# A change to a kernel

A Trainium2 kernel in Tile. Each change is traced through the code before it is run; then its result is given, and at the end why.

## The inputs

From the reference program:

~~~python
D_MODEL = 2048
BATCH = 1
SEQ = 512
DEPTH = 1
PLE_DIM = 256
HG_HEADS = 8
HG_DK = 128
HG_DV = 128
HG_WIDTH = HG_HEADS * HG_DK
HG_CHUNK = 64
MLA_HEADS = 8
MLA_NOPE = 128
MLA_ROPE = 64
MLA_V = 128
MLA_Q_LORA = 512
MLA_KV_LORA = 512
MLA_QK = MLA_NOPE + MLA_ROPE
ROPE_THETA = 10000.0
ATTN_BLOCK = 128
PEER_HEADS = 8
PEER_NKEYS = 128
PEER_N = PEER_NKEYS * PEER_NKEYS
PEER_QDIM = 256
PEER_TOPK = 16
PEER_BLOCK = 128
IN_SIZES = (HG_WIDTH, HG_WIDTH, HG_WIDTH, HG_WIDTH,
            MLA_Q_LORA, MLA_KV_LORA, MLA_ROPE, D_MODEL, D_MODEL)
IN_WIDTH = 4 * HG_WIDTH + MLA_Q_LORA + MLA_KV_LORA + MLA_ROPE + 2 * D_MODEL
NORM_EPS = 1e-6
MASK_VALUE = -1e30
kernel_name = "hybrid_hgrn2_mla_peer_block"
_drawn_inputs = setup_inputs
def setup_inputs(seed: int = 0) -> dict:
    key = jax.random.key(seed)
    ks = jax.random.split(key, 24)
    f32 = jnp.float32
    def nrm(k, shape, scale):
        return jax.random.normal(k, shape, f32) * scale
    def gain(k, shape):
        return 1.0 + 0.05 * jax.random.normal(k, shape, f32)
    L, D = DEPTH, D_MODEL
    return {
        "x": nrm(ks[0], (BATCH, SEQ, D), 1.0),
        "p": nrm(ks[1], (DEPTH, BATCH, SEQ, PLE_DIM), 1.0),
        "positions": jnp.broadcast_to(jnp.arange(SEQ, dtype=jnp.int32), (BATCH, SEQ)),
        "norm_mix": gain(ks[2], (L, D)),
        "w_in": nrm(ks[3], (L, D, IN_WIDTH), D ** -0.5),
        "lb_logits": nrm(ks[4], (DEPTH + 1, HG_WIDTH), 0.5),
        "hg_norm": gain(ks[5], (L, HG_WIDTH)),
        "mla_q_norm": gain(ks[6], (L, MLA_Q_LORA)),
        "mla_kv_norm": gain(ks[7], (L, MLA_KV_LORA)),
        "w_uq": nrm(ks[8], (L, MLA_Q_LORA, MLA_HEADS * MLA_QK), MLA_Q_LORA ** -0.5),
        "w_ukv": nrm(ks[9], (L, MLA_KV_LORA, MLA_HEADS * (MLA_NOPE + MLA_V)), MLA_KV_LORA ** -0.5),
        "w_a": nrm(ks[10], (L, HG_WIDTH, D), HG_WIDTH ** -0.5),
        "w_b": nrm(ks[11], (L, MLA_HEADS * MLA_V, D), (MLA_HEADS * MLA_V) ** -0.5),
        "w_o": nrm(ks[12], (L, D, D), D ** -0.5),
        "norm_ffn": gain(ks[13], (L, D)),
        "peer_wq": nrm(ks[14], (L, D, PEER_HEADS * PEER_QDIM), D ** -0.5),
        "peer_k1": nrm(ks[15], (L, PEER_NKEYS, PEER_QDIM // 2), (PEER_QDIM // 2) ** -0.5),
        "peer_k2": nrm(ks[16], (L, PEER_NKEYS, PEER_QDIM // 2), (PEER_QDIM // 2) ** -0.5),
        "peer_u": nrm(ks[17], (L, PEER_N, D), D ** -0.5),
        "peer_v": nrm(ks[18], (L, PEER_N, D), PEER_HEADS ** -0.5),
        "norm_ple": gain(ks[19], (L, D)),
        "w_pg": nrm(ks[20], (L, D, D), D ** -0.5),
        "w_pe": nrm(ks[21], (L, PLE_DIM, D), PLE_DIM ** -0.5),
        "norm_final": gain(ks[22], (D,)),
    }
def setup_inputs(seed=0):
    import zlib
    import numpy as np
    out = dict(_drawn_inputs(seed))
    spreads = {}
    factors = {'mla_q_norm': 5.445,
     'mla_kv_norm': 4.662,
     'norm_ple': 95.568,
     'hg_norm': 6.267,
     'norm_ffn': 3.33}
    for name, (base, spread) in spreads.items():
        noise = np.random.default_rng([zlib.crc32(name.encode()), seed]).standard_normal(out[name].shape)
        drawn = base * np.exp(spread * noise) if base else spread * noise
        out[name] = __import__('jax').numpy.asarray(drawn.astype(out[name].dtype))
    for name, factor in factors.items():
        out[name] = (out[name] * factor).astype(out[name].dtype)
    return out
~~~

## The kernel

This version passes the check below. Parts that the changes do not touch are left out, as marked.

~~~python
import math
from contextlib import ExitStack
import numpy as np
import concourse.bass as bass
import concourse.tile as tile
from concourse import mybir
from concourse._compat import with_exitstack
F32 = mybir.dt.float32
F32R = mybir.dt.float32r
U32 = mybir.dt.uint32
I32 = mybir.dt.int32
AF = mybir.ActivationFunctionType
OP = mybir.AluOpType
AX = mybir.AxisListType
PSUM = bass.MemoryType.PSUM
DRAM = bass.MemoryType.DRAM
T = 512
D = 2048
KT = 16
NA = 128
NB = T - NA
NJ = 8
RAW, SPLIT = 4, 4
TC = 32
EPS = 1e-6
NEG = -1e30
TWO_PI = 2.0 * math.pi
def _pieces(value, count, bits):
    out, rest = [], value
    for _ in range(count - 1):
        m, e = math.frexp(rest)
        p = math.ldexp(math.floor(m * 2 ** bits), e - bits)
        out.append(p)
        rest -= p
    out.append(float(np.float32(rest)))
    return out
@with_exitstack
def kernel_body(ctx: ExitStack, tc: tile.TileContext, a, dbg=None):
    nc = tc.nc
    dbg = dbg or {}
    V, S, G, TE = nc.vector, nc.scalar, nc.gpsimd, nc.tensor
    def flat(t):
        return t.rearrange("p a b -> p (a b)")
    const = ctx.enter_context(tc.tile_pool(name="const", bufs=1, side="left"))
    ws = ctx.enter_context(tc.tile_pool(name="ws", bufs=1, side="left"))
    tmp = ctx.enter_context(tc.tile_pool(name="tmp", bufs=2, side="left"))
    psA = ctx.enter_context(tc.tile_pool(name="psA", bufs=4, space=PSUM))
    psB = ctx.enter_context(tc.tile_pool(name="psB", bufs=4, space=PSUM))
    dram = ctx.enter_context(tc.tile_pool(name="dram", bufs=1, space=DRAM))
    def acc():
        return psA.tile([128, 512], F32, name="acc")
    def mx():
        return psB.tile([128, 512], F32, name="mx")
    def t2(name="t2", bufs=6):
        return tmp.tile([128, 512], F32, name="t2", bufs=bufs)
    class Ring:
        def __init__(self, pool, n, shape, dt, name):
            self.tiles = [pool.tile(shape, dt, name=f"{name}{i}") for i in range(n)]
            self.at = 0
        def __call__(self):
            t = self.tiles[self.at % len(self.tiles)]
            self.at += 1
            return t
    raws = Ring(ws, RAW, [128, 1024], F32, "raw")
    his = Ring(ws, SPLIT, [128, 1024], F32R, "hi")
    los = Ring(ws, SPLIT, [128, 1024], F32R, "lo")
    class Stream:
        def __init__(self, src, now=True):
            self.raw, self.parts = [], []
            for h in range(2):
                raw = raws()
                nc.sync.dma_start(raw, src[:, h * 1024:(h + 1) * 1024])
                self.raw.append(raw)
            if now:
                self.split()
        def split(self):
            for raw in self.raw:
                hi, lo = his(), los()
                S.activation(hi, raw, AF.Copy)
                V.tensor_tensor(lo, raw, hi.bitcast(F32), op=OP.subtract)
                self.parts.append((hi, lo))
        def part(self, i, n):
            w = 2048 // n
            h, o = divmod(i * w, 1024)
            hi, lo = self.parts[h]
            return hi[:, o:o + w], lo[:, o:o + w]
    class Ahead:
        def __init__(self, srcs):
            self.srcs = list(srcs)
            self.loaded, self.ready = [], []
            self.load()
            self.load()
            self.split()
        def load(self):
            if self.srcs:
                self.loaded.append(Stream(self.srcs.pop(0), now=False))
        def split(self):
            if self.loaded:
                w = self.loaded.pop(0)
                w.split()
                self.ready.append(w)
        def step(self):
            self.load()
            self.split()
            return self.ready.pop(0)
    def mm3(out, lh, ll, rh, rl, start, stop):
        TE.matmul(out, lhsT=lh, rhs=rh, start=start, stop=False)
        TE.matmul(out, lhsT=lh, rhs=rl, start=False, stop=False)
        TE.matmul(out, lhsT=ll, rhs=rh, start=False, stop=stop)
    def split(hi, lo, src, gain=None):
        if gain is None:
            S.activation(hi, src, AF.Copy)
            V.tensor_tensor(lo, src, hi.bitcast(F32), op=OP.subtract)
        else:
            S.activation(hi, src, AF.Copy, scale=gain)
            V.scalar_tensor_tensor(lo, src, gain, hi.bitcast(F32), op0=OP.mult, op1=OP.subtract)
    def cols_proj(src, xh, xl, kt=KT):
        w = Stream(src)
        ps = acc()
        for k in range(kt):
            mm3(ps, *w.part(k, kt), xh[:, k], xl[:, k], k == 0, k == kt - 1)
        return ps
    def rows_proj(srcs, blocks, before=None):
        ps = [acc() for _ in blocks]
# ... lines 125 to 136 left out
    def rstd_cols(ss, n, name):
        nb = ss.shape[-1]
        rc = tmp.tile([128, 4], F32, name=name, bufs=1)[:, :nb]
        m = tmp.tile([128, 4], F32, name="rc_m", bufs=1)[:, :nb]
        t = tmp.tile([128, 4], F32, name="rc_t", bufs=1)[:, :nb]
        S.activation(rc, ss, AF.Sqrt, scale=1.0 / n, bias=eps)
        V.tensor_scalar(m, ss, 1.0 / n, EPS, op0=OP.mult, op1=OP.add)
        V.reciprocal(rc, rc)
        V.tensor_tensor(t, m, rc, op=OP.mult)
        V.tensor_tensor(t, t, rc, op=OP.mult)
        V.tensor_scalar(t, t, -0.5, 1.5, op0=OP.mult, op1=OP.add)
        V.tensor_tensor(rc, rc, t, op=OP.mult)
        return rc
    def sums_over_features(sq):
        ps = mx()
        for b in range(4):
            TE.matmul(ps[:, b:b + 1], lhsT=sq[:, b * 128:(b + 1) * 128], rhs=ones[:, :1],
                      start=True, stop=True)
        return ps[:, :4]
    def rows_of(rc, out):
        nb = rc.shape[-1]
        dg = t2()[:, :nb * 128]
        for b in range(nb):
            V.tensor_scalar(dg[:, b * 128:(b + 1) * 128], ident, rc[:, b:b + 1], None, op0=OP.mult)
        ps = mx()[:, :nb * 128]
        TE.matmul(ps, lhsT=ones, rhs=dg, start=True, stop=True)
        S.activation(out, ps, AF.Copy)
        return out
    class SumSq:
        def __init__(self, acc=None):
            self.acc = tmp.tile([128, T], F32, name="sqacc", bufs=1) if acc is None else acc
            self.n = 0
        def add(self, x):
            if self.n == 0:
                S.activation(self.acc, x, AF.Square)
            else:
                s = t2()
                S.activation(s, x, AF.Square)
                V.tensor_tensor(self.acc, self.acc, s, op=OP.add)
            self.n += 1
    def dump(name, src):
        if name in dbg:
            nc.sync.dma_start(dbg[name], src)
    cst = const.tile([128, 770], F32, name="cst")
    nc.gpsimd.dma_start(cst, a["consts"])
    CM, M3, negmask = cst[:, 0:256], cst[:, 256:384], cst[:, 384:512]
    ident, iota, freq, sgn = cst[:, 512:640], cst[:, 640:768], cst[:, 768:769], cst[:, 769:770]
    tril = const.tile([128, 128], U32, name="tril")
    gains = const.tile([128, 80], F32, name="gains")
# ... lines 186 to 188 left out
    ones = const.tile([128, 128], F32, name="ones")
    V.memset(ones, 1.0)
    eps = const.tile([128, 1], F32, name="eps")
    V.memset(eps, EPS)
    V.tensor_copy(tril, CM[:, 128:256])
    ga_s = [dram.tile([128, T], F32, name=f"ga{i}") for i in range(16)]
    gb_s = [dram.tile([128, T], F32, name=f"gb{i}") for i in range(16)]
    oa_s = [dram.tile([128, T], F32, name=f"oa{i}") for i in range(8)]
    ob_s = [dram.tile([128, T], F32, name=f"ob{i}") for i in range(8)]
    x1_s = [dram.tile([128, T], F32, name=f"x1s{i}") for i in range(16)]
    sc_s = [dram.tile([128, 2048], F32, name=f"sc{i}") for i in range(4)]
    pe_s = [dram.tile([128, T], F32, name=f"pe{i}") for i in range(16)]
    z_s = dram.tile([128 // NJ, 128, NJ, NB], F32, name="z_s")
    G_s = dram.tile([NB // TC, 128, 128 * TC], F32, name="G_s")
    xpool = tc.alloc_tile_pool(name="xpool", bufs=1, side="right")
    xh = xpool.tile([128, KT, T], F32R, name="xh")
    xl = xpool.tile([128, KT, T], F32R, name="xl")
    def x_chunk(k):
        r = t2()
        nc.sync.dma_start(r, a["xT"][k])
        split(xh[:, k], xl[:, k], r, g_mix[:, k:k + 1])
    xblocks = [(xh[:, :, b * 128:(b + 1) * 128], xl[:, :, b * 128:(b + 1) * 128]) for b in range(4)]
    hg = tc.alloc_tile_pool(name="hg", bufs=1, side="left")
    ss = tmp.tile([128, 4], F32, name="ss", bufs=1)
    ss2 = tmp.tile([128, 2, 4], F32, name="ss2", bufs=1)
    def x_stats():
        for b in range(4):
            for h in range(2):
                xr = raws()
                nc.sync.dma_start(xr, a["x"][b * 128:(b + 1) * 128, h * 1024:(h + 1) * 1024])
                S.activation(xr, xr, AF.Square, accum_out=ss2[:, h, b:b + 1])
        V.tensor_tensor(ss, ss2[:, 0], ss2[:, 1], op=OP.add)
        rc = rstd_cols(ss, D, "rc_mix")
        rr = const.tile([128, T], F32, name="rr_mix")
        rows_of(rc, rr)
        return rc, rr
    def lower_bound(cs):
        lbt = hg.tile([128, 2, 512], F32, name="lbt")
# ... lines 227 to 234 left out
        V.tensor_tensor(e1, e0, e1, op=OP.add)
# ... lines 236 to 240 left out
    for i in range(2):
        t = hg.tile([128, 4, 128], F32, name=f"abuf{i}")
# ... lines 243 to 245 left out
    for hh in range(2):
# ... lines 247 to 252 left out
        g_t = hg.tile([128, 4, 512], F32, name="g_t")
        k_t = hg.tile([128, 4, 512], F32, name="k_t")
        v_t = hg.tile([128, 4, 512], F32, name="v_t")
        qT = hg.tile([128, 4, T], F32, name="qT")
        ogT = hg.tile([128, 4, T], F32, name="ogT")
# ... lines 258 to 265 left out
        for b in range(4):
            S.activation(v_t[:, b], ps_i[b], AF.Copy, scale=rc_mix[:, b:b + 1])
        for c in range(4):
            ps = cols_proj(a["w_q"][hh * 4 + c], xh, xl)
# ... lines 270 to 280 left out
        for h in range(4):
            hs = slice(h * 128, (h + 1) * 128)
            kT_ps = mx()
            for b in range(4):
                TE.transpose(kT_ps[:, b * 128:(b + 1) * 128], k_t[:, b, hs], ident)
            kT = hg.tile([128, T], F32, name="kT", bufs=4)
            S.activation(kT, kT_ps, AF.Copy)
            kTs.append(kT)
        for b in range(4):
            dps = mx()
            TE.matmul(dps, lhsT=M3, rhs=g_t[:, b], start=True, stop=True)
            e4 = t2()
            S.activation(e4, dps, AF.Exp)
            V.tensor_tensor(k_t[:, b], k_t[:, b], e4, op=OP.mult)
        for h in range(4):
            head = hh * 4 + h
            hs = slice(h * 128, (h + 1) * 128)
            e1 = hg.tile([128, 4, 128], F32, name="e1", bufs=2)
            e3 = hg.tile([128, 4, 128], F32, name="e3", bufs=1)
            qe = hg.tile([128, T], F32, name="qe", bufs=1)
            e2 = hg.tile([128, 4, 128], F32, name="e2", bufs=2)
            for bb in range(2):
                bps = mx().rearrange("p (b m t) -> p b m t", b=2, m=2)
                for b in range(2):
                    TE.matmul(bps[:, b], lhsT=g_t[:, bb * 2 + b, hs], rhs=CM, start=True, stop=True)
                o = slice(bb * 2, bb * 2 + 2)
                S.activation(e1[:, o], bps[:, :, 0], AF.Exp)
                S.activation(e2[:, o], bps[:, :, 0], AF.Exp, scale=-1.0)
                S.activation(e3[:, o], bps[:, :, 1], AF.Exp)
            qin, kin, eb = flat(e1), flat(e2), flat(e3)
            V.tensor_tensor(qin, qin, qT[:, h], op=OP.mult)
            V.tensor_tensor(kin, kin, kTs[h], op=OP.mult)
            V.tensor_tensor(qe, eb, qT[:, h], op=OP.mult)
            A_ps = mx()
            for b in range(4):
                bs = slice(b * 128, (b + 1) * 128)
                TE.matmul(A_ps[:, bs], lhsT=kin[:, bs], rhs=qin[:, bs], start=True, stop=True)
            ab = abuf[head % 2]
            for b in range(4):
                V.copy_predicated(ab[:, b], tril, A_ps[:, b * 128:(b + 1) * 128])
            states = [None]
            for n in range(7):
                dS = psB.tile([128, 512], F32, name="mx")
                r = slice((n % 2) * 64, (n % 2) * 64 + 64)
                TE.matmul(dS[:, :128], lhsT=k_t[r, n // 2, hs], rhs=v_t[r, n // 2, hs],
                          start=True, stop=True)
                st = hg.tile([128, 128], F32, name="st", bufs=10)
                if n == 0:
                    S.activation(st, dS[:, :128], AF.Copy)
                else:
                    V.scalar_tensor_tensor(st, states[-1], eb[:, n * 64 + 63:n * 64 + 64], dS[:, :128],
                                           op0=OP.mult, op1=OP.add)
                states.append(st)
            o_ps = mx()
            for b in range(4):
                bs = slice(b * 128, (b + 1) * 128)
                TE.matmul(o_ps[:, bs], lhsT=v_t[:, b, hs], rhs=ab[:, b], start=True, stop=False,
                          skip_group_check=True)
                for n in (2 * b, 2 * b + 1):
                    if n:
                        ns = slice(n * 64, n * 64 + 64)
                        TE.matmul(o_ps[:, ns], lhsT=states[n], rhs=qe[:, ns], start=False,
                                  stop=n == 2 * b + 1, skip_group_check=True)
            sq = t2()
            S.activation(sq, o_ps, AF.Square)
            ms = mx()
            TE.matmul(ms, lhsT=ones, rhs=sq, start=True, stop=True)
            S.activation(sq, ms, AF.Ln, scale=1.0 / 128, bias=eps)
            S.activation(sq, sq, AF.Exp, scale=-0.5)
            V.scalar_tensor_tensor(sq, o_ps, g_hg[:, head:head + 1], sq, op0=OP.mult, op1=OP.mult)
            V.tensor_tensor(sq, sq, ogT[:, h], op=OP.mult)
            nc.sync.dma_start(oa_s[head], sq)
            dump(f"oa{head}", sq)
    hg.release()
    def gate_proj(src, dst):
        ps = cols_proj(src, xh, xl)
        t = t2()
        V.tensor_tensor(t, ps, rr_mix, op=OP.mult)
        nc.sync.dma_start(dst, t)
    ml = tc.alloc_tile_pool(name="ml", bufs=1, side="left")
    lat = {}
    for name, src, gain in (("q", "w_mq", g_q), ("kv", "w_mkv", g_kv)):
        ch = ml.tile([128, 4, T], F32R, name=f"ch_{name}")
        cl = ml.tile([128, 4, T], F32R, name=f"cl_{name}")
        sq = SumSq()
        for c in range(4):
# ... lines 367 to 369 left out
            sq.add(t)
            split(ch[:, c], cl[:, c], t, gain[:, c:c + 1])
        rc = rstd_cols(sums_over_features(sq.acc), 512, f"rc_{name}")
        rr = ml.tile([128, T], F32, name=f"rr_{name}")
        rows_of(rc, rr)
        lat[name] = (ch, cl, rc, rr)
    cosT = ml.tile([128, T], F32, name="cosT")
    sinT = ml.tile([128, T], F32, name="sinT")
    pos_i = tmp.tile([128, T], I32, name="t2", bufs=6)
# ... lines 379 to 381 left out
    V.tensor_scalar(ang, ang, freq, None, op0=OP.mult)
# ... lines 383 to 388 left out
    S.activation(w, ang, AF.Sin, scale=0.5)
    V.tensor_tensor(w, w, w, op=OP.mult)
    V.tensor_scalar(cosT, w, -2.0, 1.0, op0=OP.mult, op1=OP.add)
    V.tensor_scalar(sinT, sinT, sgn, None, op0=OP.mult)
    dump("cosT", cosT)
    dump("sinT", sinT)
    krope = ml.tile([128, T], F32, name="krope")
    ps = cols_proj(a["w_kr"][0], xh, xl)
# ... lines 397 to 399 left out
    V.tensor_tensor(t, ps, t, op=OP.mult)
# ... lines 401 to 404 left out
    qh, ql, _, rr_q = lat["q"]
    vh, vl, rc_kv, rr_kv = lat["kv"]
    qscale = 1.0 / math.sqrt(192.0)
    V.tensor_scalar(rr_q, rr_q, qscale, None, op0=OP.mult)
    V.tensor_tensor(cosT, cosT, rr_q, op=OP.mult)
    V.tensor_tensor(sinT, sinT, rr_q, op=OP.mult)
    vblocks = [(vh[:, :, b * 128:(b + 1) * 128], vl[:, :, b * 128:(b + 1) * 128]) for b in range(4)]
    for hp in range(4):
        w = Stream(a["w_uq"][hp])
        def lat_cols(c, rh, rl):
            ps = acc()
            s = slice(c * 128, c * 128 + 128)
            for k in range(4):
                hi, lo = w.part(k, 4)
                mm3(ps, hi[:, s], lo[:, s], rh[:, k], rl[:, k], k == 0, k == 3)
            return ps
        qn = ml.tile([128, 2, T], F32, name="qn", bufs=2)
        qr = ml.tile([128, T], F32, name="qr", bufs=2)
        kn = ml.tile([128, 2, T], F32, name="kn", bufs=2)
        vv = ml.tile([128, 4, 256], F32, name="vv", bufs=2)
        for c in range(2):
            V.tensor_tensor(qn[:, c], lat_cols(c, qh, ql), rr_q, op=OP.mult)
        V.tensor_tensor(qr, lat_cols(2, qh, ql), cosT, op=OP.mult)
        t = t2()
        V.tensor_tensor(t, lat_cols(3, qh, ql), sinT, op=OP.mult)
        V.tensor_tensor(qr, qr, t, op=OP.add)
# ... lines 431 to 446 left out
        for c in range(2):
# ... lines 448 to 450 left out
            for qb in range(4):
# ... lines 452 to 457 left out
                st = tmp.tile([128, 4], F32, name="sm", bufs=4)
# ... lines 459 to 483 left out
    opool = tc.alloc_tile_pool(name="opool", bufs=1, side="right")
    ypool = tc.alloc_tile_pool(name="ypool", bufs=1, side="left")
    oh = opool.tile([128, 16, T], F32R, name="oh")
    ol = opool.tile([128, 16, T], F32R, name="ol")
# ... lines 488 to 491 left out
    yh = ypool.tile([128, 16, T], F32R, name="yh")
    yl = ypool.tile([128, 16, T], F32R, name="yl")
    for mt in range(0, 16, 2):
        ps = []
# ... lines 496 to 514 left out
    x1pool = tc.alloc_tile_pool(name="x1pool", bufs=1, side="right")
    x1 = x1pool.tile([128, 16, T], F32, name="x1")
    ph = x1pool.tile([128, 2, T], F32R, name="ph")
    pl = x1pool.tile([128, 2, T], F32R, name="pl")
    for k in range(2):
        r = t2()
        nc.sync.dma_start(r, a["pT"][k])
        split(ph[:, k], pl[:, k], r)
    sq = SumSq()
    for mt in range(16):
        r = t2()
        nc.sync.dma_start(r, a["xT"][mt])
        ps = cols_proj(a["w_o"][mt], yh, yl)
# ... lines 528 to 530 left out
        dump(f"x1{mt}", x1[:, mt])
    ypool.release()
    hpool = tc.alloc_tile_pool(name="hpool", bufs=1, side="left")
    hBh = hpool.tile([128, 16, NB], F32R, name="hBh")
    hBl = hpool.tile([128, 16, NB], F32R, name="hBl")
    hrow = hpool.tile([128, D], F32, name="hrow")
    hApool = tc.alloc_tile_pool(name="hApool", bufs=1, side="left")
    hAh = hApool.tile([128, 16, NA], F32R, name="hAh")
    hAl = hApool.tile([128, 16, NA], F32R, name="hAl")
    for m in range(16):
        if m % 8 == 0:
            w = Stream(a["w_pe"][m // 8])
        pe_ps = mx()
        for k in range(2):
            mm3(pe_ps, *w.part((m % 8) * 2 + k, 16), ph[:, k], pl[:, k], k == 0, k == 1)
        t = t2()
        S.activation(t, pe_ps, AF.Copy)
        nc.sync.dma_start(pe_s[m], t)
        if m == 3:
            rc = rstd_cols(sums_over_features(sq.acc), D, "rc_ffn")
        if m == 8:
            rr = rows_of(rc, x1pool.tile([128, T], F32, name="rr_ffn"))
    for c in range(4):
        hT_ps = mx()
        for k in range(4):
            kt = c * 4 + k
            t = t2()
            V.scalar_tensor_tensor(t, x1[:, kt], g_ffn[:, kt:kt + 1], rr, op0=OP.mult, op1=OP.mult)
            split(hAh[:, kt], hAl[:, kt], t[:, :NA])
            split(hBh[:, kt], hBl[:, kt], t[:, NA:])
            TE.transpose(hT_ps[:, k * 128:k * 128 + 128], t[:, :NA], ident)
        S.activation(hrow[:, c * 512:(c + 1) * 512], hT_ps, AF.Copy)
    dump("hrow", hrow)
    x1pool.release()
    gpool = tc.alloc_tile_pool(name="gpool", bufs=1, side="right")
    upool = tc.alloc_tile_pool(name="upool", bufs=1, side="right")
    kk_t = upool.tile([128, 2, 128], F32, name="kk_t")
    nc.scalar.dma_start(kk_t, a["kT"].rearrange("h c k -> c h k"))
    hblocks = [(hAh, hAl)] + [(hBh[:, :, b * 128:(b + 1) * 128], hBl[:, :, b * 128:(b + 1) * 128])
                              for b in range(3)]
    def topk16(val, idx, src, width):
        scr = upool.tile([128, 256], F32, name="scr", bufs=2)
        V.max(val[:, 0:8], src)
        V.max_index(idx[:, 0:8], val[:, 0:8], src)
        V.match_replace(scr[:, :width], val[:, 0:8], src, -3.0e38)
        V.max(val[:, 8:16], scr[:, :width])
        V.max_index(idx[:, 8:16], val[:, 8:16], scr[:, :width])
    scores_A = []
    def topk(b, i1o, i2o, gate):
        t = {}
        def start():
            t["scores"] = upool.tile([128, 16, 128], F32, name="scores")
            if b:
                nc.sync.dma_start(flat(t["scores"]), sc_s[b])
            else:
                scores_A.append(t["scores"])
            for n, shape, dt in (("val", [128, 16, 16], F32), ("idx", [128, 16, 16], U32),
                                 ("idf", [128, 16, 16], F32), ("cv", [128, 8, 16], F32),
                                 ("ci", [128, 8, 16], U32), ("cu", [128, 2, 8, 16], U32),
                                 ("cf", [128, 2, 8, 16], F32), ("sm8", [128, 8], F32)):
                t[n] = upool.tile(shape, dt, name=n)
        def halves(i):
            for k in range(i, i + 2):
                topk16(t["val"][:, k], t["idx"][:, k], t["scores"][:, k], 128)
        def cands(h):
            v4 = t["val"].rearrange("p (h s) k -> p h s k", s=2)
            cand = t2().rearrange("p (h x y) -> p h x y", h=2, x=16)
            for c in range(1):
                V.tensor_tensor(cand[:, c], v4[:, h + c, 0, :, None].to_broadcast([128, 16, 16]),
                                v4[:, h + c, 1, None, :].to_broadcast([128, 16, 16]), op=OP.add)
            for c in range(1):
                topk16(t["cv"][:, h + c], t["ci"][:, h + c], flat(cand[:, c]), 256)
        def decode():
            V.tensor_copy(flat(t["idf"]), flat(t["idx"]))
            V.tensor_scalar(t["cu"][:, 0], t["ci"], 4, None, op0=OP.logical_shift_right)
            V.tensor_scalar(t["cu"][:, 1], t["ci"], 15, None, op0=OP.bitwise_and)
            V.tensor_copy(t["cf"], t["cu"])
        def lookup(s, h0, out):
            i4 = t["idf"].rearrange("p (h s) k -> p h s k", s=2)
            for h in range(h0, h0 + 2):
                eq = t2().rearrange("p (x y) -> p x y", y=16)[:, :16]
                V.tensor_tensor(eq, t["cf"][:, s, h, :, None].to_broadcast([128, 16, 16]),
                                iota[:, None, :16].to_broadcast([128, 16, 16]), op=OP.is_equal)
                V.tensor_tensor(eq, eq, i4[:, h, s, None, :].to_broadcast([128, 16, 16]), op=OP.mult)
                V.tensor_reduce(out[:, h * 16:h * 16 + 16], eq, axis=AX.X, op=OP.add)
        def gates():
            cv = t["cv"]
            g3 = gate.rearrange("p (h k) -> p h k", k=16)
            V.tensor_tensor(g3, cv, cv[:, :, 0:1].to_broadcast([128, 8, 16]), op=OP.subtract)
            S.activation(gate, gate, AF.Exp)
            V.tensor_reduce(t["sm8"], g3, axis=AX.X, op=OP.add)
            V.reciprocal(t["sm8"], t["sm8"])
            V.tensor_tensor(g3, g3, t["sm8"][:, :, None].to_broadcast([128, 8, 16]), op=OP.mult)
        steps = [(0, start)]
        steps += [(2.5, lambda i=i: halves(i)) for i in range(0, 16, 2)]
# ... lines 626 to 630 left out
    gateA = gpool.tile([128, 128], F32, name="gateA")
    eA = gpool.tile([128, 128], U32, name="eA")
    zA = gpool.tile([128, 128], F32, name="zA")
    def prep_A():
        i1 = upool.tile([128, 128], F32, name="i1", bufs=2)
        i2 = upool.tile([128, 128], F32, name="i2", bufs=2)
        def experts():
            V.scalar_tensor_tensor(i1, i1, 128.0, i2, op0=OP.mult, op1=OP.add)
            V.tensor_copy(eA, i1)
            gather(a["peer_u"], 0)
            gather(a["peer_u"], 1)
            dump("eA", eA)
            dump("gateA", gateA)
        return topk(0, i1, i2, gateA) + [(1, experts)]
    rows = Ring(gpool, 2, [128, D], F32, "row")
    in_flight = {}
    def gather(tab, s):
        row = rows()
        G.indirect_dma_start(out=row, out_offset=None, in_=tab,
                             in_offset=bass.IndirectOffsetOnAxis(ap=eA[:, s:s + 1], axis=0))
        in_flight[s] = row
    def dot_u(s):
        row = in_flight.pop(s)
        V.scalar_tensor_tensor(row, row, 1.0, hrow, op0=OP.mult, op1=OP.mult,
                               accum_out=zA[:, s:s + 1])
        if s + 2 < 128:
            gather(a["peer_u"], s + 2)
        else:
            gather(a["peer_v"], s + 2 - 128)
    hkT, nhkT = {}, {}
    after_pe, after_pe_next, hold = [], [], [0]
    def prep_B(b):
        i1 = upool.tile([128, 128], F32, name="i1", bufs=2)
        i2 = upool.tile([128, 128], F32, name="i2", bufs=2)
        gt = upool.tile([128, 128], F32, name="gt", bufs=1)
        def turn():
            hkT[b] = upool.tile([128, 3, 128], F32, name="hkT", bufs=2)
            nhkT[b] = upool.tile([128, 128], F32, name="nhkT", bufs=2)
            def pe():
                ps = mx()
                for n, t in enumerate((i1, i2, gt)):
                    TE.transpose(ps[:, n * 128:n * 128 + 128], t, ident)
                def act():
                    S.activation(flat(hkT[b]), ps[:, :384], AF.Copy)
                    S.activation(nhkT[b], ps[:, :128], AF.Copy, scale=-1.0)
                return act
            after_pe.append(lambda: after_pe_next.append(pe))
            hold[0] = 2
        return topk(b + 1, i1, i2, gt) + [(0, turn)]
    stage = [None]
    def gate_tokens(t0):
        if t0 % TC == 0:
            stage[0] = upool.tile([128, 128, TC], F32, name="stage", bufs=1)
        st = stage[0]
        hot = []
        for i in range(4):
            b, t = divmod(t0 + i, 128)
            l = upool.tile([128, 128], F32, name="ohl", bufs=8)
            r = upool.tile([128, 128], F32, name="ohr", bufs=8)
            S.activation(l, iota, AF.Abs, bias=nhkT[b][:, t:t + 1])
            S.activation(l, l, AF.Relu, scale=-1.0, bias=ones[:, :1])
            V.tensor_scalar(r, iota, hkT[b][:, 1, t:t + 1], hkT[b][:, 2, t:t + 1],
                            op0=OP.is_equal, op1=OP.mult)
            hot.append((l, r))
        def pe():
            ps = mx()
            for i, (l, r) in enumerate(hot):
                TE.matmul(ps[:, i * 128:i * 128 + 128], lhsT=l, rhs=r, start=True, stop=True)
            def act():
                o = t0 % TC
                S.activation(st[:, :, o:o + 4], ps.rearrange("p (t j) -> p j t", t=4), AF.Copy)
                if o == TC - 4:
                    nc.scalar.dma_start(G_s[t0 // TC], flat(st))
            return act
        after_pe.append(pe)
        if t0 % TC == TC - 4:
            hold[0] = 2
    def merge(*lists):
        order = [((i + 0.5) / len(l), n, i) for n, l in enumerate(lists) for i in range(len(l))]
        return [lists[n][i] for _, n, i in sorted(order)]
    quads = [[(2, lambda t=t: gate_tokens(t)) for t in range(b * 128, (b + 1) * 128, 4)] for b in range(3)]
    first = prep_A()
    work = prep_B(0) + merge(prep_B(1), quads[0]) + merge(prep_B(2), quads[1]) + quads[2]
    total = sum(c for c, _ in work)
    ordered = tc.manual_schedule()
    ordered.__enter__()
    NU = 128
    NGRP = 128 // NJ
    ahead = Ahead([a["wq"][cg, q] for cg in range(4) for q in range(4)] + [a["uT"][j] for j in range(NU)]
                  + [a["vB"][divmod(n, 8)] for n in range(128)] + [a["w_pg"][i] for i in range(16)])
    first.pop(0)[1]()
    def scores_evac(ps):
        qs = []
        for b in range(4):
            q = t2()
            S.activation(q, ps[b], AF.Copy)
            qs.append(q)
        return qs
    def scores_turn(qs):
        out = []
        for q in qs:
            qT_ps = mx()
            for i in range(4):
                s = slice(i * 128, i * 128 + 128)
                TE.transpose(qT_ps[:, s], q[:, s], ident)
            q2 = t2()
            V.tensor_copy(q2, qT_ps)
            out.append(q2)
        return out
    def scores_mul(cg, q2s):
        for b, q2 in enumerate(q2s):
            sc_ps = mx()
            for i in range(4):
                s = slice(i * 128, i * 128 + 128)
                TE.matmul(sc_ps[:, s], lhsT=q2[:, s], rhs=kk_t[:, i % 2], start=True, stop=True)
            if b == 0:
                S.activation(flat(scores_A[0][:, cg * 4:cg * 4 + 4]), sc_ps, AF.Copy)
            else:
                sc = t2()
                S.activation(sc, sc_ps, AF.Copy)
                nc.scalar.dma_start(sc_s[b][:, cg * 512:(cg + 1) * 512], sc)
    by_group = [[first[2 * cg], first[2 * cg + 1], first[8 + 2 * cg], first[9 + 2 * cg]] for cg in range(4)]
    rest = first[16:]
    pending = None
    for cg in range(4):
        ps = [acc() for _ in range(4)]
        for kq in range(4):
            w = ahead.step()
            if kq == 3 and cg:
                for _, f in by_group[cg - 1]:
                    f()
            for k in range(4):
                hi, lo = w.part(k, 4)
                kt = kq * 4 + k
                for b, (bh, bl) in enumerate(hblocks):
                    TE.matmul(ps[b], lhsT=bh[:, kt], rhs=hi, start=kt == 0, stop=False)
                    TE.matmul(ps[b], lhsT=bh[:, kt], rhs=lo, start=False, stop=False)
                    TE.matmul(ps[b], lhsT=bl[:, kt], rhs=hi, start=False, stop=kt == KT - 1)
            if cg and kq == 0:
                pending = scores_turn(pending)
            if cg and kq == 1:
                scores_mul(cg - 1, pending)
        pending = scores_evac(ps)
    hApool.release()
    spent = 0.0
    late = []
    NF = 7
    start_up = {2: by_group[3][:3], 3: by_group[3][3:] + rest[:3], 4: rest[3:6], 5: rest[6:9], 6: rest[9:]}
    dots = list(range(128))
    def finish(z, j):
        zg = t2()[:, :NB]
        S.activation(zg, z, AF.Gelu)
        nc.scalar.dma_start(z_s[j // NJ, :, j % NJ], zg)
    upool_open = True
    zts = gts = ahs = als = None
    NQ = 4
    aT, parts_in = {}, {}
    def act_load(grp, q):
        js = slice(q * NQ, (q + 1) * NQ)
        zt, gt = zts(), gts()
        nc.sync.dma_start(zt, z_s[grp, :, js])
        o = (grp * NJ + q * NQ) * TC
        nc.sync.dma_start(gt.rearrange("p t j i -> p t (j i)"),
                          G_s.rearrange("t p x -> p t x")[:, :, o:o + NQ * TC])
        parts_in[grp, q] = (zt, gt)
    def act_mul(grp, j):
        zt, gt = parts_in[grp, j // NQ]
        zj = zt[:, j % NQ].rearrange("p (t i) -> p t i", i=TC)
        V.tensor_tensor(zj, zj, gt[:, :, j % NQ], op=OP.mult)
    def act_split(grp, j):
        zt, _ = parts_in[grp, j // NQ]
        aT[grp, j] = (ahs(), als())
        split(*aT[grp, j], zt[:, j % NQ])
    for j in range(NU):
        cur = ahead.step()
        for f in late:
            f()
        late = []
        for _, f in start_up.get(j, ()):
            f()
        if j >= NF:
            n = j + 1 - NF
            hold[0] = max(0, hold[0] - 1)
            while work and spent < total * n / (NU - 6 - NF) and not hold[0] and len(after_pe) < 2:
                c, f = work.pop(0)
                f()
                spent += c
            while dots and 129 - len(dots) <= 128 * n / (NU - 1 - NF) + 1e-9:
                dot_u(dots.pop(0))
        z = acc()[:, :NB]
        for k in range(KT):
            mm3(z, *cur.part(k, KT), hBh[:, k], hBl[:, k], k == 0, k == KT - 1)
        late.append(lambda z=z, j=j: finish(z, j))
        if j == 0:
            pending = scores_turn(pending)
        if j == 1:
            scores_mul(3, pending)
        todo = after_pe + after_pe_next
        after_pe.clear()
        after_pe_next.clear()
        for f in todo:
            g = f()
            if g:
                late.append(g)
        if not work and upool_open and j >= NU - 4:
            for f in late[1:]:
                f()
            late = late[:1]
            upool.release()
            upool_open = False
            vwA = tc.alloc_tile_pool(name="vwA", bufs=1, side="right")
            zts = Ring(vwA, 2, [128, 4, NB], F32, "zt")
            gts = Ring(vwA, 2, [128, NB // TC, 4, TC], F32, "gt")
            vwB = tc.alloc_tile_pool(name="vwB", bufs=1, side="right")
            ahs = Ring(vwB, NJ, [128, NB], F32R, "ah")
            als = Ring(vwB, NJ, [128, NB], F32R, "al")
            for q in range(NJ // NQ):
                act_load(0, q)
        elif not upool_open:
            for _ in range(4):
                if len(aT) < NJ:
                    q = len(aT)
                    act_mul(0, q)
                    act_split(0, q)
    for f in late:
        f()
    assert not work and not dots and not upool_open
    dump("zA", zA)
    hpool.release()
    V_ = tc.alloc_tile_pool(name="vpool", bufs=1, side="left")
    outA = V_.tile([128, D], F32, name="outA")
    x2 = V_.tile([128, 16, T], F32, name="x2")
    accT = x2[:, :, NA:]
    coef = V_.tile([128, 128], F32, name="coef")
    vwC = tc.alloc_tile_pool(name="vwC", bufs=1, side="left")
    for r, name in ((ahs, "ah"), (als, "al")):
        r.tiles = [r.tiles[(r.at + i) % NJ] for i in range(NJ)]
        r.tiles = r.tiles + [vwC.tile([128, NB], F32R, name=f"{name}x{i}") for i in range(NJ)]
        r.at = NJ
    assert len(aT) == NJ
    def axpy_v(s):
        row = in_flight.pop(s)
        if s == 0:
            V.tensor_scalar(outA, row, coef[:, 0:1], None, op0=OP.mult)
        else:
            V.scalar_tensor_tensor(outA, row, coef[:, s:s + 1], outA, op0=OP.mult, op1=OP.add)
        if s + 2 < 128:
            gather(a["peer_v"], s + 2)
    S.activation(coef, zA, AF.Gelu)
    V.tensor_tensor(coef, coef, gateA, op=OP.mult)
    def add_up(ps, d):
        V.tensor_tensor(accT[:, d], accT[:, d], ps, op=OP.add)
    def v_products(cur, grp, half):
        ps = acc()[:, :NB]
        for j in range(NJ):
            mm3(ps, *cur.part(half * NJ + j, 2 * NJ), *aT[grp, j], j == 0, j == NJ - 1)
        return ps
    late = []
    axpys = list(range(128))
    NV = (NGRP - 1) * 8
    for grp in range(NGRP - 1):
        for dp in range(8):
            n = grp * 8 + dp
            if dp % NQ == 0:
                act_load(grp + 1, dp // NQ)
            if grp == 0:
                for d in (dp * 2, dp * 2 + 1):
# ... lines 898 to 901 left out
            late = []
            act_mul(grp + 1, dp)
            while axpys and 129 - len(axpys) <= 128 * (n + 1) / NV + 1e-9:
                axpy_v(axpys.pop(0))
            act_split(grp + 1, dp)
            for half in range(2):
                ps = v_products(cur, grp, half)
                f = lambda ps=ps, d=dp * 2 + half: add_up(ps, d)
                if half:
                    late.append(f)
                else:
                    f()
    assert not axpys
# ... lines 915 to 918 left out
    tl = tc.alloc_tile_pool(name="tl", bufs=1, side="right")
    x2h = [tl.tile([128, T], F32R, name=f"x2h{d}") for d in range(16)]
    x2l = [tl.tile([128, T], F32R, name=f"x2l{d}") for d in range(16)]
# ... lines 922 to 940 left out
        ps = [v_products(cur, NGRP - 1, half) for half in range(2)]
# ... lines 942 to 950 left out
    fl = tc.alloc_tile_pool(name="fl", bufs=1, side="left")
    rr_fin = fl.tile([128, T], F32, name="rr_fin")
    sq_fin = SumSq(fl.tile([128, T], F32, name="sq_fin"))
    def gated(mt, ps, pe, s, then=lambda: None):
        t = t2()
        V.tensor_tensor(t[:, s], ps, rr[:, s], op=OP.mult)
        S.activation(t[:, s], t[:, s], AF.Sigmoid)
        then()
        V.tensor_tensor(t[:, s], t[:, s], pe[:, s], op=OP.mult)
        V.tensor_tensor(x2[:, mt, s], x2[:, mt, s], t[:, s], op=OP.add)
    def scaled(mt, s):
        S.activation(x2[:, mt, s], x2[:, mt, s], AF.Copy, scale=g_fin[:, mt:mt + 1])
    def epilogue(mt, ps, pe):
        gated(mt, ps, pe, slice(0, T))
        sq_fin.add(x2[:, mt])
        scaled(mt, slice(0, T))
    later = []
    for mt in range(16):
# ... lines 969 to 977 left out
        ps = acc()
        for k in range(KT):
            mm3(ps, *cur.part(k, KT), x2h[k], x2l[k], k == 0, k == KT - 1)
            if mt == 0 and k == 11:
                rc = rstd_cols(sums_over_features(sq.acc), D, "rc_ple")
            if mt == 1 and k == 3:
                rr = rows_of(rc, fl.tile([128, T], F32, name="rr_ple"))
        f = lambda mt=mt, ps=ps, pe=pe: epilogue(mt, ps, pe)
        (later if mt == 0 else late).append(f)
    assert not late
    H = T // 2
    q15 = t2()
    def last_gate(h, ps, then):
        s = slice(h * H, h * H + H)
        gated(15, ps, pe, s, then)
        S.activation(q15[:, s], x2[:, 15, s], AF.Square)
        scaled(15, s)
    def last_sums(h):
        sums = mx()
        for b in range(2):
            bs = slice(h * H + b * 128, h * H + b * 128 + 128)
            TE.matmul(sums[:, b:b + 1], lhsT=sq_fin.acc[:, bs], rhs=ones[:, :1], start=True, stop=False)
            TE.matmul(sums[:, b:b + 1], lhsT=q15[:, bs], rhs=ones[:, :1], start=False, stop=True)
        return rstd_cols(sums[:, :2], D, f"rc_fin{h}")
    def out_steps(h):
        s = slice(h * H, h * H + H)
        def scale(m):
            V.tensor_tensor(x2[:, m, s], x2[:, m, s], rr_fin[:, s], op=OP.mult)
            if m % 4 == 3:
                o = slice(m - 3, m + 1)
                nc.sync.dma_start(a["out"].rearrange("m p t -> p m t")[:, o, s], x2[:, o, s])
        return [lambda m=m: scale(m) for m in range(16)]
    def last_products(h, at):
        ps = acc()[:, :H]
        s = slice(h * H, h * H + H)
        for k in range(KT):
            if k in at:
                at[k]()
            mm3(ps, *cur.part(k, KT), x2h[k][:, s], x2l[k][:, s], k == 0, k == KT - 1)
        return ps
    steps = out_steps(0)
    ps0 = last_products(0, {})
    last_gate(0, ps0, lambda: None)
    rc0 = []
    ps1 = last_products(1, {8: lambda: rc0.append(last_sums(0)),
                            14: lambda: rows_of(rc0[0], rr_fin[:, :H])})
    def fill(n):
        for _ in range(min(n, len(steps))):
            steps.pop(0)()
    fill(3)
    last_gate(1, ps1, lambda: fill(2))
    fill(4)
    rc1 = last_sums(1)
    fill(16)
    rows_of(rc1, rr_fin[:, H:])
    for f in out_steps(1):
        f()
    ordered.__exit__(None, None, None)
    fl.release()
    V_.release()
    tl.release()
def _layout(i):
    def arr(n):
        return np.asarray(i[n])
    def cols(w, kt=KT):
        m = w.shape[1] // 128
        return np.ascontiguousarray(w.reshape(kt, 128, m, 128).transpose(2, 1, 0, 3)).reshape(m, 128, kt * 128)
    def rows(w):
        c = w.shape[1] // 512
        return np.ascontiguousarray(
            w.reshape(4, 4, 128, c, 512).transpose(3, 0, 2, 1, 4)).reshape(c, 4, 128, 2048)
    def lat(w):
        return np.ascontiguousarray(w.reshape(4, 128, 512).transpose(1, 0, 2)).reshape(128, 2048)
    def gain(g):
        return np.ascontiguousarray(g.reshape(-1, 128).T)
# ... lines 1053 to 1082 left out
    def pairs(w, kt, n):
        c = cols(w, kt)
        return np.ascontiguousarray(c.reshape(-1, n, 128, kt * 128).transpose(0, 2, 1, 3)).reshape(-1, 128, 2048)
# ... lines 1086 to 1102 left out
    same = (t[:, None] // 64) == (t[None, :] // 64)
# ... lines 1104 to 1115 left out
def kernel(**inputs):
# ... lines 1117 to 1121 left out
    for name, arr in _layout(inputs).items():
        arr = np.ascontiguousarray(arr)
        arrays[f"in_{name}_dram"] = arr
        aps[name] = nc.dram_tensor(f"in_{name}_dram", arr.shape, mybir.dt.from_np(arr.dtype),
                                   kind="ExternalInput").ap()
    aps["out"] = nc.dram_tensor("out_0_dram", (16, 128, T), F32, kind="ExternalOutput").ap()
# ... lines 1128 to 1133 left out
~~~

## The check

Each version is built for the chip and then run in the instruction-level simulator with its race detector on. The run must end, and the outputs must be finite and agree with the reference within bounds. A version can fail by a data race, a semaphore race, a deadlock, NaN or inf, wrong values, a read of memory that it has not written, or a refusal by the build. The simulator fills memory that was never written with NaN and refuses most reads of bytes that still belong to an earlier tile. Tile gives a tile its slot at its first write; tiles of one tag take their slots in the order in which the code first writes them, while other ready work may be reordered; a deadlock over slots is found when the kernel is built.

## Change 1, to the kernel above

~~~diff
--- before.py
+++ after.py
@@ -45,12 +45,15 @@
     ws = ctx.enter_context(tc.tile_pool(name="ws", bufs=1, side="left"))
     tmp = ctx.enter_context(tc.tile_pool(name="tmp", bufs=2, side="left"))
     psA = ctx.enter_context(tc.tile_pool(name="psA", bufs=4, space=PSUM))
-    psB = ctx.enter_context(tc.tile_pool(name="psB", bufs=4, space=PSUM))
+    psB = tc.alloc_tile_pool(name="psB", bufs=4, space=PSUM)
     dram = ctx.enter_context(tc.tile_pool(name="dram", bufs=1, space=DRAM))
     def acc():
         return psA.tile([128, 512], F32, name="acc")
+    psW = None
     def mx():
-        return psB.tile([128, 512], F32, name="mx")
+        return wide()[:, :512] if psW else psB.tile([128, 512], F32, name="mx")
+    def wide():
+        return psW.tile([128, 1024], F32, name="wide")
     def t2(name="t2", bufs=6):
         return tmp.tile([128, 512], F32, name="t2", bufs=bufs)
     class Ring:
@@ -320,7 +323,7 @@
                 V.copy_predicated(ab[:, b], tril, A_ps[:, b * 128:(b + 1) * 128])
             states = [None]
             for n in range(7):
-                dS = psB.tile([128, 512], F32, name="mx")
+                dS = mx()
                 r = slice((n % 2) * 64, (n % 2) * 64 + 64)
                 TE.matmul(dS[:, :128], lhsT=k_t[r, n // 2, hs], rhs=v_t[r, n // 2, hs],
                           start=True, stop=True)
@@ -569,7 +572,7 @@
     hblocks = [(hAh, hAl)] + [(hBh[:, :, b * 128:(b + 1) * 128], hBl[:, :, b * 128:(b + 1) * 128])
                               for b in range(3)]
     def topk16(val, idx, src, width):
-        scr = upool.tile([128, 256], F32, name="scr", bufs=2)
+        scr = upool.tile([128, 256], F32, name="scr", bufs=1)
         V.max(val[:, 0:8], src)
         V.max_index(idx[:, 0:8], val[:, 0:8], src)
         V.match_replace(scr[:, :width], val[:, 0:8], src, -3.0e38)
@@ -657,22 +660,24 @@
             gather(a["peer_u"], s + 2)
         else:
             gather(a["peer_v"], s + 2 - 128)
-    hkT, nhkT = {}, {}
+    hkT, nhkT, gparts = {}, {}, {}
     after_pe, after_pe_next, hold = [], [], [0]
     def prep_B(b):
         i1 = upool.tile([128, 128], F32, name="i1", bufs=2)
         i2 = upool.tile([128, 128], F32, name="i2", bufs=2)
         gt = upool.tile([128, 128], F32, name="gt", bufs=1)
         def turn():
-            hkT[b] = upool.tile([128, 3, 128], F32, name="hkT", bufs=2)
-            nhkT[b] = upool.tile([128, 128], F32, name="nhkT", bufs=2)
+            hkT[b] = upool.tile([128, 128], F32, name="hkT", bufs=2)
+            nhkT[b] = upool.tile([128, 128], F32, name="nhkT", bufs=1)
+            gparts[b] = upool.tile([128, 2, 128], F32R, name="gparts", bufs=1)
             def pe():
                 ps = mx()
                 for n, t in enumerate((i1, i2, gt)):
                     TE.transpose(ps[:, n * 128:n * 128 + 128], t, ident)
                 def act():
-                    S.activation(flat(hkT[b]), ps[:, :384], AF.Copy)
                     S.activation(nhkT[b], ps[:, :128], AF.Copy, scale=-1.0)
+                    S.activation(hkT[b], ps[:, 128:256], AF.Copy)
+                    split(gparts[b][:, 0], gparts[b][:, 1], ps[:, 256:384])
                 return act
             after_pe.append(lambda: after_pe_next.append(pe))
             hold[0] = 2
@@ -685,20 +690,23 @@
         hot = []
         for i in range(4):
             b, t = divmod(t0 + i, 128)
-            l = upool.tile([128, 128], F32, name="ohl", bufs=8)
-            r = upool.tile([128, 128], F32, name="ohr", bufs=8)
+            l = upool.tile([128, 128], F32R, name="ohl", bufs=8)
+            r = upool.tile([128, 2, 128], F32R, name="ohr", bufs=8)
             S.activation(l, iota, AF.Abs, bias=nhkT[b][:, t:t + 1])
-            S.activation(l, l, AF.Relu, scale=-1.0, bias=ones[:, :1])
-            V.tensor_scalar(r, iota, hkT[b][:, 1, t:t + 1], hkT[b][:, 2, t:t + 1],
-                            op0=OP.is_equal, op1=OP.mult)
+            S.activation(l, l.bitcast(F32), AF.Relu, scale=-1.0, bias=ones[:, :1])
+            V.scalar_tensor_tensor(r, iota[:, None, :].to_broadcast([128, 2, 128]), hkT[b][:, t:t + 1],
+                                   gparts[b].bitcast(F32)[:, :, t:t + 1].to_broadcast([128, 2, 128]),
+                                   op0=OP.is_equal, op1=OP.mult)
             hot.append((l, r))
         def pe():
-            ps = mx()
+            ps = wide()
             for i, (l, r) in enumerate(hot):
-                TE.matmul(ps[:, i * 128:i * 128 + 128], lhsT=l, rhs=r, start=True, stop=True)
+                TE.matmul(ps[:, i * 256:i * 256 + 256], lhsT=l, rhs=flat(r), start=True, stop=True)
             def act():
                 o = t0 % TC
-                S.activation(st[:, :, o:o + 4], ps.rearrange("p (t j) -> p j t", t=4), AF.Copy)
+                hi, lo = (ps.rearrange("p (t s j) -> p s j t", t=4, s=2)[:, n] for n in range(2))
+                S.activation(st[:, :, o:o + 4], hi, AF.Copy)
+                V.tensor_tensor(st[:, :, o:o + 4], st[:, :, o:o + 4], lo, op=OP.add)
                 if o == TC - 4:
                     nc.scalar.dma_start(G_s[t0 // TC], flat(st))
             return act
@@ -772,6 +780,8 @@
                 scores_mul(cg - 1, pending)
         pending = scores_evac(ps)
     hApool.release()
+    psB.release()
+    psW = tc.alloc_tile_pool(name="psW", bufs=2, space=PSUM)
     spent = 0.0
     late = []
     NF = 7
@@ -781,7 +791,6 @@
         zg = t2()[:, :NB]
         S.activation(zg, z, AF.Gelu)
         nc.scalar.dma_start(z_s[j // NJ, :, j % NJ], zg)
-    upool_open = True
     zts = gts = ahs = als = None
     NQ = 4
     aT, parts_in = {}, {}
@@ -811,7 +820,7 @@
         if j >= NF:
             n = j + 1 - NF
             hold[0] = max(0, hold[0] - 1)
-            while work and spent < total * n / (NU - 6 - NF) and not hold[0] and len(after_pe) < 2:
+            while work and spent < total * n / (NU - 10 - NF) and not hold[0] and len(after_pe) < 2:
                 c, f = work.pop(0)
                 f()
                 spent += c
@@ -832,29 +841,27 @@
             g = f()
             if g:
                 late.append(g)
-        if not work and upool_open and j >= NU - 4:
+        if j == NU - 7:
             for f in late[1:]:
                 f()
             late = late[:1]
+            assert not work
             upool.release()
-            upool_open = False
             vwA = tc.alloc_tile_pool(name="vwA", bufs=1, side="right")
             zts = Ring(vwA, 2, [128, 4, NB], F32, "zt")
             gts = Ring(vwA, 2, [128, NB // TC, 4, TC], F32, "gt")
             vwB = tc.alloc_tile_pool(name="vwB", bufs=1, side="right")
             ahs = Ring(vwB, NJ, [128, NB], F32R, "ah")
             als = Ring(vwB, NJ, [128, NB], F32R, "al")
-            for q in range(NJ // NQ):
-                act_load(0, q)
-        elif not upool_open:
-            for _ in range(4):
-                if len(aT) < NJ:
-                    q = len(aT)
-                    act_mul(0, q)
-                    act_split(0, q)
+        elif NU - 6 <= j < NU - 6 + NJ // NQ:
+            act_load(0, j - (NU - 6))
+        elif j >= NU - 4:
+            for q in range((j - NU + 4) * NJ // 4, (j - NU + 5) * NJ // 4):
+                act_mul(0, q)
+                act_split(0, q)
     for f in late:
         f()
-    assert not work and not dots and not upool_open
+    assert not dots
     dump("zA", zA)
     hpool.release()
     V_ = tc.alloc_tile_pool(name="vpool", bufs=1, side="left")
@@ -1024,18 +1031,18 @@
     def fill(n):
         for _ in range(min(n, len(steps))):
             steps.pop(0)()
-    fill(3)
+    fill(2)
     last_gate(1, ps1, lambda: fill(2))
     fill(4)
-    rc1 = last_sums(1)
+    rows_of(last_sums(1), rr_fin[:, H:])
     fill(16)
-    rows_of(rc1, rr_fin[:, H:])
     for f in out_steps(1):
         f()
     ordered.__exit__(None, None, None)
     fl.release()
     V_.release()
     tl.release()
+    psW.release()
 def _layout(i):
     def arr(n):
         return np.asarray(i[n])
~~~

### Trace

1. Hunks in order.
   - psB becomes hand-released. `mx()` returns `wide()[:, :512]` once `psW` is set; a `wide` tile is 1024 fp32.
   - dS goes through `mx()`.
   - `scr` drops from 2 buffers to 1.
   - prep_B: `hkT` shrinks to [128,128] with bufs=2, `nhkT` goes from bufs=2 to 1, and new `gparts` [128,2,128] F32R has bufs=1. The order of writes in `act` changes.
   - gate_tokens: `ohl` and `ohr` become F32R, `ohr` doubles, the PSUM tile is `wide`, and the evacuation is two instructions.
   - psB is released and psW opened after the score loop.
   - The work pace uses `NU - 10 - NF`. The upool release is fixed at `j == NU - 7`, loads at 122 and 123, act_mul/act_split from 124.
   - Tail: fill(2), rows_of before fill(16), psW released.

2. PSUM space. psA holds 4 tiles of 2 KiB, which is 4 banks. A wide tile is 4096 bytes, 2 banks; bufs=2 gives 4 banks. The total is 8 banks, the whole of PSUM. In psB's place nothing overlaps, because `psB.release()` precedes the new pool. dS is written before psW exists, so it still takes an `mx` slot; that hunk alters nothing.

3. Do the gate matmuls stay in a bank? Columns i*256 to i*256+256: i=0,1 fill bytes 0–2047, i=2,3 bytes 2048–4095. Each output sits in one bank. All use `start=True`; the second clears the first's written bits in that bank, but each product is one matmul and nothing accumulates, so the data stands. The Trainium skill's PSUM page says that only the bits are cleared.

4. Operands of the gate path. `l` is F32R, read back through `l.bitcast(F32)`. `r` is 256 columns, flat, F32R. The Vector instruction takes iota, a [128,1] scalar and a broadcast of gparts, all SBUF. In `act`, `split(...)` reads one PSUM input on Vector, and `hi` is SBUF; the other add reads `lo` from PSUM and `st` from SBUF. One PSUM tensor input each, which is legal. GpSimd touches none of it.

5. Live wide tiles. Can more than two be open? `len(after_pe) < 2` admits two gate closures per trip. Their `act`s run from `late` at the start of the next trip, before new tiles are written. A `turn` sets hold to 2, so its `pe` runs alone on the following trip. scores_turn at j=0 and scores_mul at j=1 read each tile before the next is written, and work starts only at j=7. Two slots suffice.

6. Single buffer of `nhkT` and `gparts`: does any quad of block b read them after block b+1's are written? The order comes from `merge(prep_B(1), quads[0])`. quads[0] has 32 entries. topk's list is partly left out, but its length follows from the consumers: start is popped, `halves` give 8, cands fill positions 8–15, and `rest` is cut into 3, 3, 3 and a tail holding gates and experts. decode, 8 lookups of two heads and gates then make 10; topk is 27 and prep_B is 28 with `turn`.

7. Merge keys near the end. gates: 26.5/28 = 0.946. Quad 30: 30.5/32 = 0.953. turn: 27.5/28 = 0.982. Quad 31: 31.5/32 = 0.984. So `turn` of block 1 comes before quad 31 of block 0 (t0=124, tokens 124–127). Even a prep list of 32 entries would put turn first, by the tie on n.

8. Trips by hand, with turn popped in trip J.
   - J: the tiles are named, the lambda goes on after_pe, hold=2, and the while loop stops. The todo list runs the lambda, so after_pe_next holds `pe`.
   - J+1: hold becomes 1, no work is popped. `pe` transposes and puts `act` in late.
   - J+2: `for f in late: f()` runs `act` first: `S.activation(nhkT[b], ps[:, :128], AF.Copy, scale=-1.0)` writes nhkT[1], then `split` writes gparts[1]. Only after that does hold reach 0, and quad 31 is popped: `S.activation(l, iota, AF.Abs, bias=nhkT[b][:, t:t + 1])` with b=0, and the Vector read of gparts[0].

9. Slots for those accesses. nhkT has one slot, held by nhkT[0]. The first write of nhkT[1] needs nhkT[0] released, which needs its last reader, quad 31's Abs for t=127. Both are ScalarE instructions, and the write is emitted earlier. The skill's PSUM page states that ScalarE's queue is strict FIFO. The write waits for a read behind it in its own queue. gparts has the same cycle. Before the change `nhkT` and `hkT` had two buffers, so block 1 took the free one; here `hkT` keeps two and does not wait.

10. Could the scheduler lift quad 31's reads above the write? The section lies inside `ordered = tc.manual_schedule()`, entered before the score loop, so instructions stand in the order the code emits them. Only its exact semantics are unprinted. The same pattern recurs for prep_B(2) with quads[1].

11. Remaining places. `scr` with one buffer is written and read in Vector order. The release at j=121 has `assert not work`; the pace reaches the total at n=111, j=117, but holds cost trips and the costs of the steps are left out, so the margin cannot be formed. Loads at 122–123 precede act_mul at 124; two per trip make eight by 127. The psum tail: rows_of writes rr_fin[:, H:], while fill(16) reads rr_fin[:, :H]; disjoint. upool grows by 4 KiB (ohr) + 1 KiB (gparts), less 1 + 2 + 0.5 KiB, a net 1.5 KiB; the pool total cannot be formed.

12. Weighing. The slot cycle of steps 8 and 9 does not depend on timing: every run of the builder traces `act` before quad 31. The assert at j=121 is only possible. The forecast is a deadlock over the single nhkT/gparts slot, found when the kernel is built.

Verdict before the run: it deadlocks (chance of passing: 8 in 100).

### Result

The version deadlocked.

~~~text
DeadlockException: Deadlock detected!
Tile nhkT_15681 (needed by I-15811, InstActivation from kernel.py::678) is waiting for a slot of tag 'nhkT' (without tag= or offset=, a tile's tag is its name) of pool 'upool' (bufs=1); all of that tag's slots are held by nhkT_12281.
If the tiles on a line above must be live at the same time, raise bufs= for their tag or give some of them another tag.
  line 1135, in kernel: with _tile.TileContext(nc) as tc:
~~~

## Trying a fix

Steps 7 to 9 found it. The needed nhkT_15681, written by I-15811 at line 678, is a later block's tile; nhkT_12281 holds the single slot until its block's quad 31 has read it. Moving each `turn` behind that quad serves `gparts` too and needs no extra buffer.

~~~diff
--- before.py
+++ after.py
@@ -719,5 +719,7 @@
     quads = [[(2, lambda t=t: gate_tokens(t)) for t in range(b * 128, (b + 1) * 128, 4)] for b in range(3)]
     first = prep_A()
-    work = prep_B(0) + merge(prep_B(1), quads[0]) + merge(prep_B(2), quads[1]) + quads[2]
+    preps = [prep_B(b) for b in range(3)]
+    work = (preps[0] + merge(preps[1][:-1], quads[0]) + preps[1][-1:]
+            + merge(preps[2][:-1], quads[1]) + preps[2][-1:] + quads[2])
     total = sum(c for c, _ in work)
     ordered = tc.manual_schedule()
~~~

Each new `nhkT` and `gparts` write now follows every read of the previous block's tiles, for both later blocks. `turn` and quad 31 each still set `hold` to 2, so the swap adds no held trip, though pacing may shift a pop before `assert not work` at j=121. The buffers do not grow. What the deadlock may still hide is a race or wrong values in the new F32R gate path. Chance of passing: 82 in 100.

The patched version passed the check.

The run confirms that the new order builds and passes, though not on a chip; the `gparts` half was not tested alone. The patch cures the fault. It gives up emitting blocks 1 and 2's `turn` before the previous block's quad 31. "each `turn`" is too wide: block 0's stays. `bufs=2` for `nhkT` and `gparts` would also separate the tiles, but the 1.5 KiB more does not fit beside the other pools; that was not run.

## Why change 1 failed

The deciding rule comes from the check's slot rule, the manual schedule and ScalarE's in-order queue: a tile that reuses its tag's only slot must be first written after the old tile's last read. Before the change `nhkT` had two buffers, and the gate values lay in `hkT`, which also had two, so the next block's write took a free slot ahead of quad 31.

On a chip. The build stops while the instructions are being ordered, so no program exists and nothing reaches a chip.

The trace in hindsight. The forecast was right. Steps 6 to 9 decided it, and they hold. Step 6 inferred the length of topk's list from its consumers, since those lines are left out, and step 7 covered a longer list by the tie. Step 10 left open what `tc.manual_schedule()` permits; the result settles that the later reads were not lifted above the write. The doubt in step 11 about `assert not work` at `j == NU - 7` is settled: the patched version keeps that assert and passes. It held in the failing version too, since the message is raised at `with _tile.TileContext(nc) as tc:`, where the scheduling is done on exit, after the whole body has been traced. The space total that step 11 could not form fits in the patched version, which leaves the buffers as they were. The cycle on `gparts` is not named by the message, since `nhkT` is written first; it is likely, and no run shows it alone.

To carry over. When a change cuts a tag's buffers under a manual schedule, run the merged work list by hand at each hand-over of a slot and check that the last use of the tile that holds the slot is emitted before the first write of the tile that takes it, counting deferred closures and holds.
